# A change to a kernel

A Trainium2 kernel in Tile. Each change is traced through the code before it is run; then its result is given, and at the end why.

## The inputs

From the reference program:

~~~python
D_MODEL = 1024
BATCH = 1
SEQ = 512
DEPTH = 1
MEM_LEN = 256
D_MIX = D_MODEL
D_DIFF = D_MIX // 2
D_HGRN = D_MIX // 4
D_XMEM = D_MIX // 4
H_DIFF = 4
DH_DIFF = D_DIFF // (2 * H_DIFF)
H_HGRN = 4
DK_HGRN = D_HGRN // H_HGRN
H_XMEM = 4
DH_XMEM = D_XMEM // H_XMEM
D_IN_PROJ = 3 * D_DIFF + 5 * D_HGRN + D_XMEM
Q_BLOCK = 128
HGRN_CHUNK = 16
N_EXPERTS = 32
TOP_K = 4
D_EXPERT = D_MODEL
SWIGLU_ALPHA = 1.702
SWIGLU_LIMIT = 7.0
MOE_BLOCK = 256
NORM_EPS = 1e-5
kernel_name = "hybrid_diffattn_hgrn2_memxattn_moe_encoder"
_first_inputs = setup_inputs
_narrow_inputs = setup_inputs
~~~

The reference program's inputs, by name, type and shape:

~~~text
x: float32 [1, 512, 1024]
mem: float32 [1, 256, 1024]
w_in: float32 [1, 1024, 3072]
lam_q1: float32 [1, 64]
lam_k1: float32 [1, 64]
lam_q2: float32 [1, 64]
lam_k2: float32 [1, 64]
diff_norm_w: float32 [1, 128]
hgrn_lb_fwd: float32 [2, 256]
hgrn_lb_bwd: float32 [2, 256]
hgrn_norm_w: float32 [1, 256]
w_mem_kv: float32 [1, 1024, 512]
w_o: float32 [1, 1024, 1024]
ln1_g: float32 [1, 1024]
ln1_b: float32 [1, 1024]
router_w: float32 [1, 1024, 32]
router_b: float32 [1, 32]
w_gate_up: float32 [1, 32, 1024, 2048]
b_gate_up: float32 [1, 32, 2048]
w_down: float32 [1, 32, 1024, 1024]
b_down: float32 [1, 32, 1024]
ln2_g: float32 [1, 1024]
ln2_b: float32 [1, 1024]
~~~

## The kernel

This version passes the check below. Parts that the changes do not touch are left out, as marked.

~~~python
import math
from contextlib import ExitStack
import concourse.bass as bass
import concourse.tile as tile
from concourse import mybir
from concourse.bass import ds
from concourse._compat import with_exitstack
F32 = mybir.dt.float32
F32R = mybir.dt.float32r
BF16 = mybir.dt.bfloat16
I32 = mybir.dt.int32
U32 = mybir.dt.uint32
AF = mybir.ActivationFunctionType
OP = mybir.AluOpType
AX = mybir.AxisListType
PSUM = bass.MemoryType.PSUM
DRAM = bass.MemoryType.DRAM
T, D, P = 512, 1024, 128
NT, KD = T // P, D // P
E, TOPK = 32, 4
BIG = 8192
# ... lines 22 to 27 stand in the diff
EPS = 1e-5
@with_exitstack
def tile_encoder_layer(ctx: ExitStack, tc: tile.TileContext, a, out, dbg=None, stage=9):
    nc = tc.nc
    dbg = dbg or {}
    def dump(name, ap):
        if name in dbg:
            nc.sync.dma_start(dbg[name], ap)
    def raw_ap(t, off, dims):
        return bass.AP(tensor=t.tensor, offset=t.offset + off, ap=dims)
    def rsqrt_newton(y, v, tmp, scale=1.0, one=True):
        nc.vector.tensor_scalar(tmp, v, scale, EPS, op0=OP.mult, op1=OP.add)
        nc.vector.tensor_scalar(v, v, -0.5 * scale, -0.5 * EPS, op0=OP.mult, op1=OP.add)
        nc.vector.tensor_scalar(tmp.bitcast(I32), tmp.bitcast(I32), 1, None, op0=OP.logical_shift_right)
        nc.vector.tensor_scalar(y.bitcast(I32), tmp.bitcast(I32), -1.0, float(0x5f3759df), op0=OP.mult, op1=OP.add)
        for _ in range(3):
            if one:
                nc.vector.scalar_tensor_tensor(tmp, y, y, v, op0=OP.mult, op1=OP.mult)
            else:
                nc.vector.tensor_mul(tmp, y, y)
                nc.vector.tensor_mul(tmp, tmp, v)
            nc.vector.scalar_tensor_tensor(y, tmp, 1.5, y, op0=OP.add, op1=OP.mult)
    def layer_norm(row, w, gb):
        nc.vector.bn_aggr(w[:, 12:14], w[:, 0:12].rearrange("p (c s) -> p c s", s=6))
        rsqrt_newton(w[:, 15:16], w[:, 13:14], w[:, 16:17])
        nc.vector.scalar_tensor_tensor(row, row, w[:, 12:13], gb[:, 0, :], op0=OP.subtract, op1=OP.mult)
        nc.vector.scalar_tensor_tensor(row, row, w[:, 15:16], gb[:, 1, :], op0=OP.mult, op1=OP.add)
    cst = ctx.enter_context(tc.tile_pool(name="cst", bufs=1))
    dram = ctx.enter_context(tc.tile_pool(name="dram", bufs=1, space=DRAM))
    right, late, mid, left = ExitStack(), ExitStack(), ExitStack(), ExitStack()
    ab = right.enter_context(tc.tile_pool(name="ab", bufs=1, side="right"))
# ... lines 59 to 62 left out
    ps = psx.enter_context(tc.tile_pool(name="ps", bufs=1, space=PSUM))
    def s8(name, shape, dt=F32):
        return ab.tile(shape, dt, name=name, tag="s8", bufs=6)
    def x8(name, shape, dt=F32):
        return lx.tile(shape, dt, name=name, tag="x8", bufs=3)
    def s4(name, shape, dt=F32):
        return ab.tile(shape, dt, name=name, tag="s4", bufs=7)
    def x4(name, shape, dt=F32):
        return lx.tile(shape, dt, name=name, tag="x4", bufs=2)
    def t2(name):
        return ab.tile([P, T], F32, name=name, tag="t2", bufs=5)
    def bank(shape, name="gen"):
        return ps.tile(shape, F32, name=name, tag="gen", bufs=gen)
    M = 256
    ms = s8("ms", [P, KD, M])
    def chunk(c, pool=None, bufs=3, first=False):
        res = []
        pool = pool or pa
        for u in range(2):
            if first:
                nc.sync.dma_start(ms[:, 4 * u:4 * u + 4, :], a["memT"][4 * u:4 * u + 4].rearrange("k p t -> p k t"))
            r = (s4("raw", [P, 4, 256]) if c == 13 else
                 pool.tile([P, 4, 256], F32, name="raw", tag="raw", bufs=3 if bufs == 3 else 1))
            nc.sync.dma_start(r, a["wp"][c][:, 1024 * u:1024 * u + 1024].rearrange("p (k n) -> p k n", k=4))
            res.append([r, pool, bufs])
# ... lines 88 to 91 left out
    def split(w, us=(0, 1)):
        for i in us:
            r, pool, bufs = w[i]
            wh = pool.tile([P, 4, 256], F32R, name="wh", tag="wh", bufs=bufs)
            wl = pool.tile([P, 4, 256], F32R, name="wl", tag="wl", bufs=bufs)
            split_into(wh, wl, r)
            w[i] = (wh, wl)
        return w
    def split_into(wh, wl, r):
        nc.scalar.activation(wh, r, AF.Copy)
        nc.vector.tensor_sub(wl, r, wh.bitcast(F32))
    y_dram = dram.tile([T * TOPK, D], F32, name="y_dram")
    def clear():
        zero = s4("zero", [P, D])
        nc.gpsimd.memset(zero, 0.0)
        for i in range(T * TOPK // P):
            nc.sync.dma_start(raw_ap(y_dram, i * P * D, [[D, P], [1, D]]), zero)
            yield
    clears = clear()
    w12 = chunk(12, first=True)
    w13 = chunk(13)
    xr = []
    for i in range(2):
        xr.append(s8("xr", [P, 4, T]))
        nc.sync.dma_start(xr[i], a["xT"][4 * i:4 * i + 4].rearrange("k p t -> p k t"))
# ... lines 117 to 119 left out
    ident = cst.tile([P, P], F32, name="ident")
    nc.vector.tensor_scalar(ident, pj, 0.0, None, op0=OP.is_equal)
    before = lx.tile([P, P], BF16, name="before")
    nc.vector.tensor_scalar(before, pj, 0.0, None, op0=OP.is_gt)
    rws = lx.tile([P, KD, 2, E], F32, name="rws")
    nc.gpsimd.dma_start(rws[:, :, 1, :], raw_ap(a["router_w"], 0, [[E, P], [P * E, KD], [1, E]]))
    rbias = lx.tile([P, E], F32, name="rbias")
    nc.gpsimd.dma_start(rbias, raw_ap(a["router_b"], 0, [[0, P], [1, E]]))
    lnT = lx.tile([P, 2, KD], F32, name="lnT")
    nc.gpsimd.dma_start(lnT, a["ln1T"])
    one1 = ab.tile([P, P], F32, name="one1")
    nc.vector.memset(one1, 1.0)
    lamv = t2("lamv")[:, 0:256].rearrange("p (a b) -> p a b", a=4)
    for i, n in enumerate(("lam_q1", "lam_k1", "lam_q2", "lam_k2")):
        nc.gpsimd.dma_start(lamv[:, i, :], raw_ap(a[n], 0, [[0, P], [1, 64]]))
    lbr = ab.tile([P, 2, 4], F32, name="lbr")
    for i, n in enumerate(("hgrn_lb_fwd", "hgrn_lb_bwd")):
        for r in range(2):
            nc.gpsimd.dma_start(lbr[64 * i:64 * i + 64, r, :], raw_ap(a[n], 256 * r, [[1, 64], [64, 4]]))
    nw = ab.tile([P, 3], F32, name="nw")
    nc.gpsimd.dma_start(nw[:, 0:1], raw_ap(a["diff_norm_w"], 0, [[1, P], [1, 1]]))
    nc.gpsimd.dma_start(nw[:, 1:3], raw_ap(a["hgrn_norm_w"], 0, [[1, P], [P, 2]]))
    xh = px.tile([P, KD, T], F32R, name="xh", tag="xh", bufs=1)
    xl = px.tile([P, KD, T], F32R, name="xl", tag="xl", bufs=1)
    def split_x(ks):
        for k in ks:
            src = xr[k // 4][:, k % 4, :]
            nc.scalar.activation(xh[:, k, :], src, AF.Copy)
            nc.vector.tensor_sub(xl[:, k, :], src, xh[:, k, :].bitcast(F32))
    def three(p, xh, xl, wh, wl, first, last=False):
        nc.tensor.matmul(p, xh, wh, start=first, stop=False)
        nc.tensor.matmul(p, xl, wh, start=False, stop=False)
        nc.tensor.matmul(p, xh, wl, start=False, stop=last)
    def chan(w, j, xh=xh, xl=xl, n=T):
        p = ps.tile([P, T], F32, name="mm", tag="mm", bufs=MM)
        s = slice(j * P, (j + 1) * P)
        for k in range(KD):
# ... lines 157 to 160 left out
            nc.tensor.matmul(p[:, :n], wl[:, c, s], xh[:, k, :], start=False, stop=(k == KD - 1))
        return p
    def tok(w, tt, xh=xh, xl=xl, p=None):
        p = ps.tile([P, 2, 256], F32, name="mm", tag="mm", bufs=MM) if p is None else p
        for i in range(2):
            s = slice((tt + i) * P, (tt + i + 1) * P)
            for k in range(KD):
# ... lines 168 to 171 left out
                nc.tensor.matmul(p[:, i, :], xh[:, k, s], wl[:, c, :], start=False, stop=(k == KD - 1))
        return p
    s12 = lx.tile([P, 2, E], F32, name="s12")
    def router_sums():
        for c in range(2):
            nc.vector.tensor_mul(rws[:, :, c, :], rws[:, :, 1, :], lnT[:, c, :].unsqueeze(2).to_broadcast([P, KD, E]))
        p = bank([P, 2 * E])
        for k in range(KD):
            nc.tensor.matmul(p, one1, rws[:, k].rearrange("p c e -> p (c e)"), start=(k == 0), stop=(k == KD - 1))
# ... lines 181 to 184 left out
    mh, ml = s8("mh", [P, KD, M], F32R), s8("ml", [P, KD, M], F32R)
    with tc.manual_schedule(engines={e.engine for e in (nc.tensor, nc.vector, nc.scalar)}):
        pk = [ps.tile([P, T], F32, name="mm", tag="mm", bufs=MM) for j in range(2)]
        for u in range(2):
            k4 = slice(4 * u, 4 * u + 4)
            split_into(mh[:, k4, :], ml[:, k4, :], ms[:, k4, :])
            wh, wl = split(w12, (u,))[u]
            for j in range(2):
                s = slice(j * P, (j + 1) * P)
# ... lines 194 to 198 left out
        for j in range(2):
            nc.scalar.activation(mkT[:, j, :], pk[j][:, 0:M], AF.Copy)
# ... lines 201 to 233 left out
    def proj_tok(c, dst, d0=0, fn=AF.Copy):
        w = split(chunk(c))
        for tt in (0, 2):
# ... lines 237 to 312 left out
    def levels():
# ... lines 314 to 318 left out
        for l in range(6):
            m = 1 << l
            Kz = s8("Kz", [P, 4, T])
            for i in range(2):
                nc.scalar.activation(halves(Kz, m)[:, :, i, :], halves(K, m)[:, :, i, :], AF.Copy,
                                     scale=kmask[:, i:i + 1])
# ... lines 325 to 337 left out
    def hgrn_head(h):
# ... lines 339 to 362 left out
        for i in range(2):
            base = own[:, 0:T]
            dst = bass.AP(tensor=base.tensor, offset=base.offset + i * T + (1 - i) * P,
# ... lines 366 to 379 left out
        for tt in range(NT):
# ... lines 381 to 397 left out
    def diff_scores(h, qt):
# ... lines 399 to 403 left out
        for m in range(2):
# ... lines 405 to 409 left out
            nc.vector.tensor_tensor_reduce(out=e, in0=p, in1=bias[0][:, o:o + T], op0=OP.add, op1=OP.max,
                                           scale=1.0, scalar=-3.0e38, accum_out=st[:, m:m + 1])
# ... lines 412 to 504 left out
    for i in range(n + lag + 2):
# ... lines 506 to 511 left out
        if 0 <= i - 2 < n:
            h, qt = units[i - 2]
            diff_transpose(h, qt, es.pop(i - 2))
            if qt == NT - 1:
                diff_values(h)
                rms(catd[:, :, h, :], 128, slice(4 * h, 4 * h + 4))
# ... lines 518 to 529 left out
    ps = psx.enter_context(tc.tile_pool(name="ps2", bufs=1, space=PSUM, reuse_waits="tile"))
    pb1 = mid.enter_context(tc.tile_pool(name="pb1", bufs=1, reuse_waits="tile"))
    wos = [split(chunk(14 + c, pb1, 4)) for c in range(2)]
    cTh = px.tile([P, KD, T], F32R, name="cTh", tag="xh", bufs=1)
    cTl = px.tile([P, KD, T], F32R, name="cTl", tag="xl", bufs=1)
    def cat_t(k):
        p = bank([P, NT, P])
        for tt in range(NT):
            src = (catd[:, tt, k, :] if k < 4 else catg[:, tt, (k - 4) * P:(k - 3) * P] if k < 6 else
                   catm[:, tt, 2 * (k - 6):2 * (k - 6) + 2, :].rearrange("p h d -> p (h d)"))
            nc.tensor.transpose(p[:, tt, :], src, ident)
        pf = p.rearrange("p a b -> p (a b)")
        sc = dnw if k < 4 else nw[:, 1 + k - 4:2 + k - 4] if k < 6 else 1.0
        nc.scalar.activation(cTh[:, k, :], pf, AF.Copy, scale=sc)
        nc.vector.scalar_tensor_tensor(cTl[:, k, :], pf, sc, cTh[:, k, :].bitcast(F32), op0=OP.mult, op1=OP.subtract)
# ... lines 545 to 547 left out
    gb = x8("gb", [P, 2, D])
    nc.scalar.dma_start(gb[:, 0, :], raw_ap(a["ln1_g"], 0, [[0, P], [1, D]]))
    nc.scalar.dma_start(gb[:, 1, :], raw_ap(a["ln1_b"], 0, [[0, P], [1, D]]))
    hs = []
    for i in range(2):
        hs.append(x8("hs", [P, 2, D]))
        nc.scalar.dma_start(hs[i], raw_ap(a["x"], 2 * i * P * D, [[D, P], [P * D, 2], [1, D]]))
    lnt = cst.tile([P, NT, 20], F32, name="lnt")
    h_dram = dram.tile([T, D], F32, name="h_dram")
# ... lines 557 to 573 left out
    wrow = cst.tile([P, KD], F32, name="wrow")
    nc.gpsimd.iota(wrow, pattern=[[P, KD]], base=0, channel_multiplier=1, allow_small_or_imprecise_dtypes=True)
    wrow2 = cst.tile([P, KD], F32, name="wrow2")
    nc.gpsimd.tensor_scalar(wrow2, wrow, 2.0, None, op0=OP.mult)
    cur = cst.tile([P, 1], F32, name="cur")
    nc.vector.memset(cur, 0.0)
    posm = cst.tile([P, NT, E], F32, name="posm")
    R = cst.tile([P, NT, E, 3], F32, name="R")
    sel = cst.tile([P, NT, E], BF16, name="sel")
    hT, rt_w = {}, {}
    def transposed(tt, u):
        if u == 0:
            hT[tt] = x4("hT", [P, KD, P])
        p = bank([P, 4, P])
        for k in range(4):
            nc.tensor.transpose(p[:, k, :], hs[tt // 2][:, tt % 2, (4 * u + k) * P:(4 * u + k + 1) * P], ident)
        nc.scalar.activation(hT[tt][:, 4 * u:4 * u + 4, :], p, AF.Copy)
    def statistics(tt):
        w = lnt[:, tt, :]
        nc.vector.bn_aggr(w[:, 12:14], w[:, 0:12].rearrange("p (c s) -> p c s", s=6))
        rsqrt_newton(w[:, 15:16], w[:, 13:14], w[:, 16:17])
        nc.vector.tensor_scalar(w[:, 18:19], w[:, 12:13], -1.0, None, op0=OP.mult)
        nc.vector.tensor_mul(w[:, 17:18], w[:, 18:19], w[:, 15:16])
    def normed(tt):
        ht, w = hs[tt // 2][:, tt % 2, :], lnt[:, tt, :]
        nc.scalar.activation(ht[:, 512:D], ht[:, 512:D], AF.Identity, bias=w[:, 17:18], scale=w[:, 15:16])
        nc.gpsimd.tensor_mul(ht[:, 512:D], ht[:, 512:D], gb[:, 0, 512:D])
        nc.gpsimd.tensor_add(ht[:, 512:D], ht[:, 512:D], gb[:, 1, 512:D])
        nc.vector.scalar_tensor_tensor(ht[:, 0:512], ht[:, 0:512], w[:, 12:13], gb[:, 0, 0:512],
                                       op0=OP.subtract, op1=OP.mult)
        nc.vector.scalar_tensor_tensor(ht[:, 0:512], ht[:, 0:512], w[:, 15:16], gb[:, 1, 0:512],
                                       op0=OP.mult, op1=OP.add)
        nc.gpsimd.dma_start(h_dram[tt * P:(tt + 1) * P, :], ht)
    b3 = [P, TOPK, E]
    def over_k(dst, t):
        nc.vector.tensor_reduce(dst, t.rearrange("p k e -> p e k"), axis=AX.X, op=OP.add)
    def best_four(tt):
        p = bank([P, E])
        for k in range(KD):
            nc.tensor.matmul(p, hT[tt][:, k, :], rws[:, k, 0, :], start=(k == 0), stop=(k == KD - 1))
# ... lines 614 to 616 left out
        nc.vector.scalar_tensor_tensor(lg, s12[:, 0, :], lnt[:, tt, 18:19], p, op0=OP.mult, op1=OP.add)
        nc.vector.scalar_tensor_tensor(lg, lg, lnt[:, tt, 15:16], s12[:, 1, :], op0=OP.mult, op1=OP.add)
# ... lines 619 to 621 left out
        nc.vector.tensor_scalar(sm[:, 0:1], best[:, 0:1], -1.0, None, op0=OP.mult)
# ... lines 623 to 630 left out
    def positions(tt):
# ... lines 632 to 636 left out
        nc.vector.scalar_tensor_tensor(posm[:, tt, :], p, 1.0, dense, op0=OP.add, op1=OP.mult)
        nc.vector.tensor_scalar(posm[:, tt, :], posm[:, tt, :], -1.0, None, op0=OP.add)
    def gates(tt):
        eq, _, g4, sm = rt_w[tt]
        nc.vector.reciprocal(sm[:, 1:2], sm[:, 1:2])
        nc.vector.tensor_scalar(g4, g4, sm[:, 1:2], None, op0=OP.mult)
        nc.vector.tensor_mul(eq[:, 1], eq[:, 0], g4.unsqueeze(2).to_broadcast(b3))
        over_k(R[:, tt, :, 2], eq[:, 1])
        nc.vector.tensor_mul(eq[:, 1], eq[:, 0], ik.unsqueeze(2).to_broadcast(b3))
        over_k(R[:, tt, :, 1], eq[:, 1])
        nc.vector.tensor_scalar(R[:, tt, :, 1], R[:, tt, :, 1], itok[:, 1, tt:tt + 1], None, op0=OP.add)
        nc.vector.tensor_copy(R[:, tt, :, 0], itok[:, 0, tt:tt + 1].to_broadcast([P, E]))
    def counts():
        p = bank([P, E])
        for tt in range(NT):
# ... lines 652 to 668 left out
    def places(tt):
        if tt == 0:
            x0.extend(ps.tile([P, 4, P], F32, name="x0", tag="x0", bufs=2) for i in range(2))
        o = o0[tt] = lx.tile([P, P], F32, name="o0", tag="o0", bufs=2)
        nc.vector.tensor_tensor(o, islot, posm[:, tt, 0:1].to_broadcast([P, P]), op=OP.is_equal)
    def rows_of_first(tt, u):
        o = o0[tt]
        for k in range(4 * u, 4 * u + 4):
            nc.tensor.matmul(x0[k // 4][:, k % 4, :], hs[tt // 2][:, tt % 2, k * P:(k + 1) * P], o,
                             start=(tt == 0 and k % 4 == 0), stop=(tt == NT - 1 and k % 4 == 3))
    right.close()
    MR, MO = 7, 4
    F = D
    WGU = a["w_gate_up"].rearrange("l e d f -> (l e d) f")
    mb = ctx.enter_context(tc.tile_pool(name="mb", bufs=1, side="right", reuse_waits="tile"))
    mr = ctx.enter_context(tc.tile_pool(name="mr", bufs=1, side="right", reuse_waits="tile"))
    pb2 = mid.enter_context(tc.tile_pool(name="pb2", bufs=1, side="right", reuse_waits="tile"))
# ... lines 686 to 692 stand in the diff
        if isinstance(r, tuple):
            for c in range(2):
                nc.sync.dma_start(r[c], src[:, c, :])
        else:
            nc.sync.dma_start(r.rearrange("p (c f) -> p c f", c=2), src)
        return r
    for c in (16, 17):
        r = raw_mr()
        nc.sync.dma_start(r, a["wp"][c])
        wos.append([[r[:, 1024 * u:1024 * u + 1024].rearrange("p (k n) -> p k n", k=4), pb2, 4] for u in range(2)])
    braw = raw_mr()
    BB = ((0, 2 * F, a["b_gate_up"]), (64, F, a["b_down"]))
    for r, n, src in BB:
        for i in range(2):
            nc.scalar.dma_start(braw[r + 32 * i:r + 32 * i + 32, 0:n], raw_ap(src, 0, [[n, E], [1, n]]))
    early = {("gu", 0, k): load("gu", 0, k, raw_mr()) for k in range(4)}
    for c in (("gu", 0, 4), ("gu", 1, 0)):
        early[c] = load(*c, raw_mr())
    bb = mb.tile([P, 2 * F], F32R, name="bb")
    def biases():
        for r, n, _ in BB:
            nc.scalar.activation(bb[r:r + 64, 0:n], braw[r:r + 64, 0:n], AF.Copy)
            lo = slice(r + 32, r + 64)
            nc.gpsimd.tensor_sub(bb[lo, 0:n], braw[lo, 0:n], bb[lo, 0:n].bitcast(F32))
        early["gu", 1, 1] = load("gu", 1, 1, raw_mr())
    ps_o = {}
    def w_o(tt, c2):
        p = ps_o[tt, c2] = ps.tile([P, 2, 256], F32, name="mm", tag="mm", bufs=MM)
        for i in range(2):
            for j, k in enumerate(korder):
                wh, wl = wos[2 * c2 + i][k // 4]
                c = k % 4
                s = slice(tt * P, (tt + 1) * P)
                nc.tensor.matmul(p[:, i, :], cTh[:, k, s], wh[:, c, :], start=(j == 0), stop=False)
                nc.tensor.matmul(p[:, i, :], cTl[:, k, s], wh[:, c, :], start=False, stop=False)
                nc.tensor.matmul(p[:, i, :], cTh[:, k, s], wl[:, c, :], start=False, stop=(j == KD - 1))
    def resid(tt, c2):
        p, ht = ps_o.pop((tt, c2)), hs[tt // 2][:, tt % 2, :]
        s = slice(c2 * 512, c2 * 512 + 512)
        nc.vector.scalar_tensor_tensor(ht[:, s], ht[:, s], ALPHA, p.rearrange("p a b -> p (a b)"),
                                       op0=OP.mult, op1=OP.add)
        nc.vector.bn_stats(lnt[:, tt, 6 * c2:6 * c2 + 6], ht[:, s])
# ... lines 735 to 784 left out
    mo = ctx.enter_context(tc.tile_pool(name="mo", bufs=1, side="right", reuse_waits="tile"))
    def whigh(r):
        wh, wl = (mo.tile([P, 2 * F], F32R, name="w" + n, tag="w" + n, bufs=3) for n in "hl")
        r = [(t, wh[:, F * i:F * i + t.shape[1]], wl[:, F * i:F * i + t.shape[1]])
             for i, t in enumerate(r if isinstance(r, tuple) else (r,))]
        for t, h, _ in r:
            nc.scalar.activation(h, t, AF.Copy)
# ... lines 792 to 796 left out
    def wsplit(r):
        return wlow(whigh(r))
    xg2 = [mo.tile([P, D], F32, name="xg%d" % i) for i in range(2)]
    for t in xg2:
        nc.gpsimd.memset(t, 0.0)
    def raw_mo(i):
        last = i >= MO - 2
        return mo.tile([P, 2 * F], F32, name="wr", tag="wr%d" % last, bufs=2 if last else MO - 2)
    for k in range(MO):
        if k == MO - 2:
            early["gu", 0, 0] = [wsplit(early["gu", 0, 0])]
        early["gu", 1, k + 2] = load("gu", 1, k + 2, raw_mo(k))
# ... lines 809 to 815 left out
    split1 = {1: whigh(early["gu", 0, 1])}
    best_four(3)
    normed(3)
    split1[2] = whigh(early["gu", 0, 2])
# ... lines 820 to 831 left out
    late.close()
    mz = ctx.enter_context(tc.tile_pool(name="mz", bufs=1, reuse_waits="tile"))
    WGU2 = a["w_gate_up"].rearrange("l e d (c f) -> (l e d c) f", c=2)
    WDN = a["w_down"].rearrange("l e f d -> (l e f) d")
    hi, lo = (mz.tile([P, KD, P], F32R, name="xT0" + n, tag="xT0" + n, bufs=1) for n in "hl")
    for u in range(2):
        s = slice(4 * u, 4 * u + 4)
        nc.scalar.activation(hi[:, s, :], x0[u], AF.Copy)
        nc.vector.tensor_sub(lo[:, s, :], x0[u], hi[:, s, :].bitcast(F32))
    xT = {0: (hi, lo)}
    order.__exit__(None, None, None)
# ... lines 843 to 854 stand in the diff
            nc.tensor.matmul(p[:, 0:3], oh[:, tt, :], rcols(tt), start=(tt == 0), stop=(tt == NT - 1))
        r = mz.tile([P, 2], F32, name="slot", tag="slot" + z, bufs=6)
        it, iy = (mz.tile([P, 1], I32, name="slot" + n, tag="slot" + n + z, bufs=6) for n in "ty")
        itf, g = r[:, 0:1], r[:, 1:2]
        nc.vector.tensor_scalar(itf, p[:, 0:1], float(BIG), None, op0=OP.add)
        nc.vector.tensor_copy(it, itf)
        nc.vector.tensor_scalar(iy, p[:, 1:2], float(BIG), None, op0=OP.add)
        nc.vector.tensor_copy(g, p[:, 2:3])
        return it, iy, g, itf
    def tpair(name):
        return tuple(mz.tile([P, KD, P], F32R, name=name + n, tag=name + n, bufs=1) for n in "hl")
    def thalf(src, dst, u):
        (hi, lo), s = dst, slice(4 * u, 4 * u + 4)
        p = mp.tile([P, 4, P], F32, name="pt", tag="pt", bufs=2)
        for k in range(4):
            nc.tensor.transpose(p[:, k, :], src[:, (4 * u + k) * P:(4 * u + k + 1) * P], ident)
        nc.scalar.activation(hi[:, s, :], p, AF.Copy)
        nc.vector.tensor_sub(lo[:, s, :], p, hi[:, s, :].bitcast(F32))
    def tsplit(src, name):
        dst = tpair(name)
        for u in range(2):
            thalf(src, dst, u)
        return dst
    def gather(it, i):
        xg = xg2[i % 2]
        nc.gpsimd.indirect_dma_start(out=xg, out_offset=None, in_=h_dram[:, :],
                                     in_offset=bass.IndirectOffsetOnAxis(ap=it[:, :1], axis=0),
                                     bounds_check=T - 1, oob_is_err=False)
# ... lines 883 to 905 stand in the diff
        return mp.tile([P, 2, 512], F32, name="yy", tag="yy", bufs=1)
    def gate(p):
        pv = p.rearrange("p b (f u) -> p (b f) u", u=2)
        glu = mz.tile([P, F], F32, name="glu", tag="glu", bufs=1)
        nc.vector.tensor_scalar(glu, pv[:, :, 0], 7.0, None, op0=OP.min)
        return glu
    def sigmoid(glu):
        sg = mz.tile([P, F], F32, name="sg", tag="sg", bufs=1)
        nc.scalar.activation(sg, glu, AF.Sigmoid, scale=1.702)
        return sg
    def linear(p):
        pv = p.rearrange("p b (f u) -> p (b f) u", u=2)
        lin = mz.tile([P, F], F32, name="lin", tag="lin", bufs=1)
        nc.vector.tensor_scalar(lin, pv[:, :, 1], 7.0, -7.0, op0=OP.min, op1=OP.max)
        return lin
    def act(glu, sg, lin, eng):
        eng.tensor_mul(glu, glu, sg)
        nc.vector.scalar_tensor_tensor(glu, lin, 1.0, glu, op0=OP.add, op1=OP.mult)
        return glu
    def flat(p):
        return p.rearrange("p a b -> p (a b)")
    def banks(p):
        return [p[:, b, :] for b in range(p.shape[1])]
    def store(p, iy, g):
        y = mz.tile([P, D], F32, name="y", tag="y", bufs=2)
        nc.scalar.activation(y, p, AF.Copy, scale=g)
        scatter(y, iy)
    def keep(p, g, tags, bufs):
        h, l = (mz.tile([P, D], F32R, name=t, tag=t, bufs=bufs) for t in tags)
        s = [slice(512 * b, 512 * b + 512) for b in range(2)]
        for b in range(2):
            nc.scalar.activation(h[:, s[b]], p[b], AF.Copy, scale=g)
        for b in range(2):
            nc.vector.scalar_tensor_tensor(l[:, s[b]], p[b], g, h[:, s[b]].bitcast(F32), op0=OP.mult, op1=OP.subtract)
# ... lines 940 to 943 left out
    def onehot(match):
        o = mz.tile([P, P], F32R, name="oneh", tag="oneh", bufs=3)
        nc.vector.tensor_tensor(o, erow.to_broadcast([P, P]), match.to_broadcast([P, P]), op=OP.is_equal)
        return o
    def expert_slots(e, oh):
        return slots(oh, lambda tt: R[:, tt, e, :])
    def mz2(*tags):
        return tuple(mz.tile([P, F], F32, name=t, tag=t, bufs=n) for t, n in tags)
    tc.no_sync_barrier()
    n = nc.values_load(ntrip, min_val=0, max_val=15)
    with tc.For_i(0, n, 1):
# ... lines 955 to 957 left out
        tmp = mz.tile([P, F], F32, name="lin", tag="lin", bufs=1)[:, 0:NT * 3 * E]
        tmp = tmp.rearrange("p (t c e) -> p t c e", t=NT, c=3)
        widx = cst.tile([P, 3, KD], I32, name="widx")
        nc.vector.tensor_scalar(s1, cend, cur, None, op0=OP.is_gt)
        nc.vector.scalar_tensor_tensor(s1, cum, cur, s1, op0=OP.is_le, op1=OP.mult)
# ... lines 963 to 967 left out
        nc.vector.tensor_scalar(ei[:, 1:2], ei[:, 1:2], 128.0, 128.0, op0=OP.mult, op1=OP.add)
        nc.vector.tensor_scalar(ei[:, 2:3], ei[:, 0:1], float(D), None, op0=OP.mult)
        nc.vector.tensor_scalar(widx[:, 2, :], wrow, ei[:, 2:3], None, op0=OP.add)
        for c in range(2):
            nc.vector.tensor_scalar(ei[:, 3:4], ei[:, 2:3], 2.0, float(c), op0=OP.mult, op1=OP.add)
# ... lines 973 to 976 left out
        nc.vector.tensor_mul(tmp[:, :, 0, :], posm, sb)
        nc.vector.tensor_reduce(pe, tmp[:, :, 0, :], axis=AX.X, op=OP.add)
        nc.vector.tensor_scalar(pe, pe, ei[:, 1:2], None, op0=OP.subtract)
        nc.vector.tensor_mul(tmp.rearrange("p t c e -> p t e c"), R,
                             s1.unsqueeze(1).unsqueeze(3).to_broadcast([P, NT, E, 3]))
        nc.vector.tensor_reduce(Re, tmp, axis=AX.X, op=OP.add)
        def rows(w, c, k):
            wi = mz.tile([P, 1], I32, name="wi", tag="wi", bufs=2)
            nc.vector.tensor_copy(wi, widx[:, c, k:k + 1])
            wl = mz.tile([P, D], F32R, name="y", tag="y", bufs=2)
            wh = mz.tile([P, D], F32R, name="y", tag="y", bufs=2)
            r = mz.tile([P, D], F32, name="sg", tag="sg", bufs=1)
            nc.gpsimd.indirect_dma_start(out=r, out_offset=None, in_=w,
                                         in_offset=bass.IndirectOffsetOnAxis(ap=wi[:, :1], axis=0),
                                         bounds_check=w.shape[0] - 1, oob_is_err=False)
            nc.scalar.activation(wh, r, AF.Copy)
            nc.vector.tensor_sub(wl, r, wh.bitcast(F32))
            return wh, wl
        it, iy, g, _ = slots(slot_map(pe), lambda tt: Re[:, tt, :])
        xr = tsplit(gather(it, 0), "xT1")
        oneh = onehot(ei[:, 0:1])
        p = hh()
# ... lines 999 to 1011 stand in the diff
    early[("gu", 0, 7)] = load("gu", 0, 7, mz2(("glu", 1), ("lin", 1)))
    early[("gu", 1, 2 + MO)] = load("gu", 1, 2 + MO, mz2(("y", 2), ("y", 2)))
    seq = [(kind, e - d, k) for e in range(E + 1) for kind, d, n in (("gu", 0, KD), ("dn", 1, 4))
           for k in range(n) if 0 <= e - d < E]
    sub = {}
    for k in split1:
        sub["gu", 0, k] = wlow(split1[k])
        del early["gu", 0, k]
# ... lines 1020 to 1025 stand in the diff
            early[c] = load(*c, raw())
    def ahead():
# ... lines 1028 to 1036 stand in the diff
    def prepare(e, part):
# ... lines 1038 to 1048 stand in the diff
                store(flat(py[e]), sl[e][1], sl[e][2])
            else:
                yl.append(keep(banks(py[e]), sl[e][2], ("lin", "sg"), 1))
        if part == 1:
# ... lines 1053 to 1067 stand in the diff
        if k in (0, 1, 5, 6):
            c, b = k // 5, k % 5
            r, s = 32 * c, slice(512 * b, 512 * b + 512)
# ... lines 1071 to 1077 stand in the diff
    order = tc.manual_schedule(engines={nc.sync.engine, *busy})
    order.__enter__()
    for e in range(E):
        ph[e] = hh()
        for k in range(KD):
            if e or k:
                ahead()
            gu_rows(ph[e], xT[e], k, 0, sub.pop(("gu", e, k)))
# ... lines 1086 to 1101 stand in the diff
                for c, n in enumerate(("ln2_g", "ln2_b")):
                    nc.sync.dma_start(xg2[0][32 * c:32 * c + 1, :], raw_ap(a[n], 0, [[D, 1], [1, D]]))
            if e == E - 2 and k == 7:
# ... lines 1105 to 1115 stand in the diff
            py[e - 1] = yy()
        for k in range(4):
            z = e == E - 1
            if k == 0:
                glu[e] = gate(ph[e])
            if k == 1:
                lin[e] = linear(ph[e])
            if e > 0:
                ahead()
            if k == 0:
                sg[e] = sigmoid(glu[e])
            if k == 1:
# ... lines 1128 to 1245 stand in the diff
    a = {n: np.ascontiguousarray(i[n]) for n in _INS}
    w = a.pop("w_in")[0]
    dq, dk, dv, hq, ff, fb, hi, hg, mq = np.split(w, np.cumsum([512, 512, 512, 256, 256, 256, 256, 256]), axis=1)
    fs = np.stack([ff.reshape(D, 4, 64), fb.reshape(D, 4, 64)], axis=2).reshape(D, 512)
    cols = np.concatenate([hq, fs, hg, hi, dq, dk, dv, mq, a.pop("w_mem_kv")[0], a.pop("w_o")[0]], axis=1)
    n = cols.shape[1] // 256
    a["wp"] = np.ascontiguousarray(cols.reshape(KD, P, n, 256).transpose(2, 1, 0, 3).reshape(n, P, KD * 256))
    a["xT"] = np.ascontiguousarray(a["x"][0].T.reshape(KD, P, T))
    a["ln1T"] = np.ascontiguousarray(np.stack([a[n].reshape(KD, P).T for n in ("ln1_g", "ln1_b")], axis=1))
    a["memT"] = np.ascontiguousarray(a.pop("mem")[0].T.reshape(KD, P, -1))
    return a
_INS = ['x', 'mem', 'w_in', 'lam_q1', 'lam_k1', 'lam_q2', 'lam_k2', 'diff_norm_w', 'hgrn_lb_fwd', 'hgrn_lb_bwd',
        'hgrn_norm_w', 'w_mem_kv', 'w_o', 'ln1_g', 'ln1_b', 'router_w', 'router_b', 'w_gate_up', 'b_gate_up',
        'w_down', 'b_down', 'ln2_g', 'ln2_b']
def kernel(**inputs):
# ... lines 1261 to 1265 left out
    for name, v in layouts({n: _np.asarray(inputs[n]) for n in _INS}).items():
        arrays[f"in_{name}_dram"] = v
        aps[name] = nc.dram_tensor(f"in_{name}_dram", v.shape, mybir.dt.from_np(v.dtype), kind="ExternalInput").ap()
    out = nc.dram_tensor("out_0_dram", (1, T, D), F32, kind="ExternalOutput").ap()
# ... lines 1270 to 1273 left out
~~~

## The check

Each version is built for the chip and then run in the instruction-level simulator with its race detector on. The run must end, and the outputs must be finite and agree with the reference within bounds. A version can fail by a data race, a semaphore race, a deadlock, NaN or inf, wrong values, a read of memory that it has not written, or a refusal by the build. The simulator fills memory that was never written with NaN and refuses most reads of bytes that still belong to an earlier tile. Tile gives a tile its slot at its first write; tiles of one tag take their slots in the order in which the code first writes them, while other ready work may be reordered; a deadlock over slots is found when the kernel is built.

## Change 1, to the kernel above

~~~diff
--- before.py
+++ after.py
@@ -22,6 +22,7 @@
 MM, GEN = 2, 6
 MULS = "pp"
 FT = 2
+PAIRS = (7, 11, 13, 15, 19, 21, 23, 27, 29)
 KPE, PL = (0, 0, 0, 1), (1, 1, 1, 1)
 LAM_INIT = 0.8 - 0.6 * math.exp(-0.3 * 0)
 ALPHA = 2.0 ** 0.25
@@ -686,7 +687,9 @@
     def raw_mr():
         return mr.tile([P, 2 * F], F32, name="wr", tag="wr", bufs=MR)
     def load(kind, e, k, r):
-        if kind == "gu":
+        if kind == "h":
+            src = raw_ap(h_dram, 2 * k * P * D, [[D, P], [P * D, 2], [1, D]])
+        elif kind == "gu":
             src = WGU[e * D + k * P:e * D + (k + 1) * P, :].rearrange("p (c f) -> p c f", c=2)
         else:
             src = raw_ap(a["w_down"], (e * F + 2 * k * P) * D, [[D, P], [P * D, 2], [1, D]])
@@ -843,12 +846,15 @@
     tc.no_sync_barrier()
     psx.close()
     mp = ctx.enter_context(tc.tile_pool(name="mp", bufs=1, space=PSUM))
-    def slot_map(pos):
-        oh = mz.tile([P, NT, P], F32, name="oh", tag="oh", bufs=2)
+    pairs = []
+    def slot_map(pos, u=0):
+        if u == 0:
+            pairs.append(mz.tile([P, NT, 2, P], F32R, name="oh", tag="oh", bufs=1))
+        oh = pairs[-1][:, :, u, :]
         b3 = [P, NT, P]
         nc.vector.tensor_tensor(oh, islot.unsqueeze(1).to_broadcast(b3), pos.unsqueeze(2).to_broadcast(b3),
                                 op=OP.is_equal)
-        return oh
+        return oh.bitcast(F32)
     def slots(oh, rcols, z=""):
         p = mp.tile([P, 512], F32, name="pt", tag="pt", bufs=2)
         for tt in range(NT):
@@ -883,23 +889,23 @@
         return xg
     nraw = [0]
     def raw():
-        i = nraw[0] % (MR + MO)
+        i = nraw[0]
         nraw[0] += 1
-        return raw_mo(i - MR) if i >= MR else raw_mr()
+        return raw_mr() if i >= LAP * (MR + MO) or i % (MR + MO) < MR else raw_mo(i % (MR + MO) - MR)
     def products(sums, w):
         for i, n in ((0, 2), (1, 1)):
-            for p, s, x, first in sums:
+            for p, s, x, first, last in sums:
                 for j in range(n):
-                    nc.tensor.matmul(p, x[j], w[i][:, s], start=(first and i + j == 0), stop=False)
+                    nc.tensor.matmul(p, x[j], w[i][:, s], start=(first and i + j == 0), stop=(last and i == 1))
     def gu_rows(p, xT, k, b0, w):
-        products([(p[:, b0 + i, :], slice(512 * i, 512 * i + 512), [t[:, k, :] for t in xT], k == 0)
+        products([(p[:, b0 + i, :], slice(512 * i, 512 * i + 512), [t[:, k, :] for t in xT], k == 0, False)
                   for i in range(w[0].shape[1] // 512)], w)
     def dn_rows(p, aT, f0, w):
         products([(p[b], slice(u * D + 512 * b, u * D + 512 * b + 512), [t[:, f0 + u, :] for t in aT],
-                   f0 + u == 0) for u in range(w[0].shape[1] // D) for b in range(2)], w)
-    def add_bias(p, oneh, r):
+                   f0 + u == 0, f0 + u == KD - 1) for u in range(w[0].shape[1] // D) for b in range(2)], w)
+    def add_bias(p, oneh):
         for b in range(len(p)):
-            nc.tensor.matmul(p[b], oneh[r, :], bb[r, 512 * b:512 * b + 512], start=False, stop=True)
+            nc.tensor.matmul(p[b], oneh[0:64, :], bb[0:64, 512 * b:512 * b + 512], start=False, stop=True)
     def hh():
         return mp.tile([P, 4, 512], F32, name="hh", tag="hh", bufs=1)
     def yy():
@@ -999,13 +1005,12 @@
         for k in range(KD):
             for c in range(2):
                 gu_rows(p, xr, k, 2 * c, rows(WGU2, c, k))
-        add_bias(banks(p), oneh, slice(0, 64))
+        add_bias(banks(p), oneh)
         glu = gate(p)
         aT = tsplit(act(glu, sigmoid(glu), linear(p), nc.vector), "aT")
         p = yy()
         for k in range(KD):
             dn_rows(banks(p), aT, k, rows(WDN, 2, k))
-        add_bias(banks(p), oneh, slice(64, P))
         store(flat(p), iy, g)
     early[("gu", 0, 5)] = load("gu", 0, 5, mz2(("xT1h", 1), ("xT1l", 1)))
     early[("gu", 0, 6)] = load("gu", 0, 6, mz2(("aTh", 1), ("aTl", 1)))
@@ -1020,6 +1025,12 @@
     sub["gu", 0, 0] = early.pop(("gu", 0, 0))[0]
     todo = [c for c in seq if c not in sub]
     rest = [c for c in todo if c not in early]
+    LAP = 4
+    i = todo.index(rest[LAP * (MR + MO)])
+    todo[i:i] = [("h", 0, 0), ("h", 0, 1)]
+    rest = [c for c in todo if c not in early]
+    hrow = {}
+    by_pe = {e for a in PAIRS for e in (a, a + 1)}
     def refill():
         if rest:
             c = rest.pop(0)
@@ -1028,9 +1039,14 @@
         if todo:
             c = todo.pop(0)
             r = early.pop(c)
-            sub[c] = wsplit(r)
+            if c[0] == "h":
+                split_rows(c[2], r)
+            else:
+                sub[c] = wsplit(r)
             if not isinstance(r, tuple):
                 refill()
+            if c[0] == "h":
+                ahead()
     sl, oneh, yl = {}, {}, []
     ohs = {}
     py, ph, glu, sg, lin, aT = {}, {}, {}, {}, {}, {}
@@ -1038,11 +1054,33 @@
         if e >= E:
             return
         if part == 0:
-            ohs[e] = slot_map(posm[:, :, e])
+            ohs[e] = slot_map(posm[:, :, e], (e + 1) % 2 if pairs else 0)
         else:
             sl[e] = expert_slots(e, ohs.pop(e))
-            if e:
+            if e and e not in by_pe:
                 xg[e] = gather(sl[e][0], e)
+    def pick_rows(e, u):
+        if u == 0:
+            for i in (e, e + 1):
+                xT[i] = tpair("xT%d" % (i % 2))
+        for j in range(2):
+            p = mp.tile([P, 512], F32, name="pt", tag="pt", bufs=2)
+            pv = p.rearrange("p (k i s) -> p k i s", k=2, i=2)
+            for k in range(2):
+                c = slice((2 * u + k) * P, (2 * u + k + 1) * P)
+                for tt in range(NT):
+                    nc.tensor.matmul(pv[:, k], hrow[tt][j][:, c], pairs[-1][:, tt], start=(tt == 0), stop=(tt == NT - 1))
+            for i in range(2):
+                dst = xT[e + i][j][:, 2 * u:2 * u + 2, :]
+                if j == 0:
+                    nc.scalar.activation(dst, pv[:, :, i, :], AF.Copy)
+                else:
+                    nc.vector.tensor_copy(dst, pv[:, :, i, :])
+    def split_rows(i, r):
+        t = [mo.tile([P, 2 * F], F32R, name="wr", tag="wr%d" % j, bufs=2) for j in range(2)]
+        split_into(*t, r)
+        for u in range(2):
+            hrow[2 * i + u] = [v[:, u * D:(u + 1) * D] for v in t]
     def finish(e, part):
         if part == 0 and e >= 0:
             if e < E - 2:
@@ -1053,15 +1091,24 @@
             aT[e + 1] = tpair("aT" if e + 1 < E - 1 else "xT0")
         if part > 0:
             thalf(glu[e + 1], aT[e + 1], part - 1)
-    def slab():
-        return raw().rearrange("p (c d) -> p c d", c=2)
     def last_rows(k):
         if k in (4, 5):
             i = k - 4
-            ohl.append(mz.tile([P, NT, P], F32R, name="ohl", tag="oh", bufs=2))
+            if i == 0:
+                t = mz.tile([P, NT, 2, P], F32R, name="oh", tag="oh", bufs=1)
+                ohl.extend([t[:, :, 0, :], t[:, :, 1, :]])
             for tt in range(NT):
                 nc.vector.tensor_scalar(ohl[i][:, tt, :], islot, float(P * tt), sl[E - 2 + i][3],
                                         op0=OP.add, op1=OP.is_equal)
+        if k == 8:
+            t = mz.tile([P, 2, NT, P], F32R, name="glu", tag="glu", bufs=1)
+            gt.extend(t[64:P, j] for j in range(2))
+            p = mp.tile([P, NT, P], F32, name="pt", tag="pt", bufs=2)
+            for tt in range(NT):
+                for r in (64, 96):
+                    nc.tensor.matmul(p[r:r + 32, tt, :], R[:, tt, :, 2], ident, start=True, stop=True)
+            nc.scalar.activation(gt[0], p[64:P], AF.Copy)
+            nc.vector.tensor_sub(gt[1][0:32], p[64:96], gt[0][0:32].bitcast(F32))
         if k < 0:
             one1.append(mz.tile([P, P], F32R, name="oneh", tag="oneh", bufs=3))
             nc.vector.memset(one1[0].bitcast(F32), 1.0)
@@ -1071,7 +1118,7 @@
             p = mp.tile([P, 512], F32, name="pt", tag="pt", bufs=2)
             nc.tensor.matmul(p, one1[0].bitcast(F32)[r:r + 1, :], xg2[0][r:r + 1, s], start=True, stop=True)
             nc.scalar.activation(gb2[c][:, s], p, AF.Copy)
-    ohl, one1, gb2 = [], [], xg2[::-1]
+    ohl, one1, gt, gb2 = [], [], [], xg2[::-1]
     xg = {}
     for _ in range(len(sub)):
         refill()
@@ -1086,16 +1133,16 @@
             if e == 0:
                 if k in (0, 1):
                     prepare(1, k)
-                if k in (4, 5):
-                    prepare(0, k - 4)
+                if k in (2, 3):
+                    prepare(0, k - 2)
+                if k in (5, 6):
+                    prepare(2, k - 5)
             elif k == 0:
                 finish(e - 2, 0)
             elif k in (FT, FT + 1):
                 finish(e - 2, k - FT + 1)
-            if k in (2, 4) and (e > 0 or k == 2):
+            if k in (2, 4) and e > 0:
                 prepare(e + 2, k // 2 - 1)
-            if e == 0 and k == 6:
-                prepare(2, 1)
             if k == 3:
                 oneh[e] = onehot(ie[:, e:e + 1])
             if e == E - 2 and k == 0:
@@ -1105,11 +1152,11 @@
                 last_rows(-1)
             if e == E - 1:
                 last_rows(k)
-            if k in (6, 7) and e + 1 < E and e > 0:
+            if k in (6, 7) and e + 1 < E and e > 0 and e + 1 not in by_pe:
                 if k == 6:
                     xT[e + 1] = tpair("xT%d" % ((e + 1) % 2))
                 thalf(xg[e + 1], xT[e + 1], k - 6)
-        add_bias(banks(ph[e]), oneh[e], slice(0, 64))
+        add_bias(banks(ph[e]), oneh[e])
         if e == 0:
             xT[1] = tsplit(xg[1], "xT1")
         if e > 0:
@@ -1128,118 +1175,129 @@
                 act(glu[e], sg[e], lin[e], nc.gpsimd)
             if e > 0:
                 dn_rows(banks(py[e - 1]), aT[e - 1], 2 * k, sub.pop(("dn", e - 1, k)))
+            if e + 1 in PAIRS:
+                pick_rows(e + 1, k)
             if k == 2 and z:
                 finish(e - 1, 1)
                 finish(e - 1, 2)
-        if e > 0:
-            add_bias(banks(py[e - 1]), oneh[e - 1], slice(64, P))
+                last_rows(8)
     def place(tt, i):
         for b in range(2):
+            s = slice(512 * b, 512 * b + 512)
+            if i == 0:
+                for j, n in ((0, 64), (1, 32)):
+                    nc.tensor.matmul(sums[tt][b], gt[j][0:n, tt, :], bb[64:64 + n, s],
+                                     start=(j == 0 and tt not in HPE), stop=False)
             for j in range(2):
-                nc.tensor.matmul(sums[tt][b], ohl[i][:, tt, :], yl[i][j][:, 512 * b:512 * b + 512],
-                                 start=(i + j == 0), stop=(tt not in last and i + j == 2))
-    def add_pe(tt, k):
+                nc.tensor.matmul(sums[tt][b], ohl[i][:, tt, :], yl[i][j][:, s], start=False,
+                                 stop=(tt not in YPE and i + j == 2))
+    def h_pe(tt):
+        for b in range(2):
+            for i, j in ((0, 0), (0, 1), (1, 0)):
+                nc.tensor.matmul(sums[tt][b], aident[i], hrow[tt][j][:, 512 * b:512 * b + 512],
+                                 start=(i + j == 0), stop=False)
+    def h_row(tt):
+        for j in range(2):
+            nc.vector.scalar_tensor_tensor(ys[tt][0], hrow[tt][j].bitcast(F32), ALPHA, ys[tt][0],
+                                           op0=OP.mult, op1=OP.add)
+    def y_pe(tt, k):
         for b in range(2):
             nc.tensor.matmul(sums[tt][b], ident, ys[tt][k][:, 512 * b:512 * b + 512],
-                             start=False, stop=(k == last[tt]))
-    def add(tt, y):
-        row = hrs[tt]
-        nc.vector.scalar_tensor_tensor(row, row, scales[tt], y, op0=OP.mult, op1=OP.add)
-        scales[tt] = 1.0
-    def add_h(tt):
-        for b in range(2):
-            nc.tensor.matmul(sums[tt][b], aident, hrs[tt][:, 512 * b:512 * b + 512], start=False, stop=False)
+                             start=False, stop=(k == YPE[tt]))
+    def y_row(tt, k, to=0, eng=nc.vector):
+        eng.tensor_add(ys[tt][to], ys[tt][to], ys[tt][k])
     def stats(tt):
-        for c in range(2):
-            nc.vector.bn_stats(lnt[:, tt, 6 * c:6 * c + 6], sums[tt][c])
-    def add_sums(tt):
-        w, row = lnt[:, tt, :], hrs[tt]
+        w, row = lnt[:, tt, :], ys[tt][0]
         for c in range(2):
             s = slice(512 * c, 512 * c + 512)
-            nc.vector.scalar_tensor_tensor(row[:, s], row[:, s], scales[tt], sums[tt][c], op0=OP.mult, op1=OP.add)
-            nc.vector.bn_stats(w[:, 6 * c:6 * c + 6], row[:, s])
-    def norm(tt):
-        w = lnt[:, tt, :]
-        nc.vector.bn_aggr(w[:, 12:14], w[:, 0:12].rearrange("p (c s) -> p c s", s=6))
-        rsqrt_newton(w[:, 15:16], w[:, 13:14], w[:, 16:17])
-        if tt == NT - 1:
-            return
-        nc.vector.scalar_tensor_tensor(w[:, 17:18], w[:, 12:13], -1.0, w[:, 15:16], op0=OP.mult, op1=OP.mult)
+            if tt not in YPE:
+                nc.vector.tensor_add(row[:, s], row[:, s], sums[tt][c])
+            nc.vector.bn_stats(w[:, 6 * c:6 * c + 6], sums[tt][c] if tt in YPE else row[:, s])
+    def norm(tts):
+        for tt in tts:
+            w = lnt[:, tt, :]
+            nc.vector.bn_aggr(w[:, 12:14], w[:, 0:12].rearrange("p (c s) -> p c s", s=6))
+        t = slice(tts[0], tts[-1] + 1)
+        rsqrt_newton(lnt[:, t, 15], lnt[:, t, 13], lnt[:, t, 16], one=False)
+        if tts[0] in FIN:
+            nc.vector.scalar_tensor_tensor(lnt[:, t, 17], lnt[:, t, 12], -1.0, lnt[:, t, 15], op0=OP.mult, op1=OP.mult)
+    def scaled(tt):
+        w, row = lnt[:, tt, :], ys[tt][0]
         for c in range(2):
             s = slice(512 * c, 512 * c + 512)
-            nc.scalar.activation(hrs[tt][:, s], hrs[tt][:, s] if tt < 2 else sums[tt][c], AF.Identity,
+            nc.scalar.activation(row[:, s], sums[tt][c] if tt in YPE else row[:, s], AF.Identity,
                                  bias=w[:, 17:18], scale=w[:, 15:16])
-    def finished(tt, engs):
-        row = hrs[tt]
+    def finished(tt):
+        row = ys[tt][0]
         for c in range(2):
             s = slice(512 * c, 512 * c + 512)
-            if tt == NT - 1:
-                nc.vector.scalar_tensor_tensor(row[:, s], sums[tt][c], lnt[:, tt, 12:13], gb2[0][:, s],
-                                               op0=OP.subtract, op1=OP.mult)
+            if tt in FIN:
+                g, b = FIN[tt][2 * c:2 * c + 2]
+                g.tensor_mul(row[:, s], row[:, s], gb2[0][:, s])
+                b.tensor_add(row[:, s], row[:, s], gb2[1][:, s])
+            else:
+                nc.vector.scalar_tensor_tensor(row[:, s], sums[tt][c] if tt in YPE else row[:, s], lnt[:, tt, 12:13],
+                                               gb2[0][:, s], op0=OP.subtract, op1=OP.mult)
                 nc.vector.scalar_tensor_tensor(row[:, s], row[:, s], lnt[:, tt, 15:16], gb2[1][:, s],
                                                op0=OP.mult, op1=OP.add)
-            else:
-                engs[0].tensor_mul(row[:, s], row[:, s], gb2[0][:, s])
-                engs[1].tensor_add(row[:, s], row[:, s], gb2[1][:, s])
             (nc.scalar if tt == NT - 1 else nc.sync).dma_start(out[0, tt * P:(tt + 1) * P, s], row[:, s])
-    hrs, ys, sums, scales, last = {}, {}, {}, [ALPHA] * NT, {2: 3, 3: 2}
+    ys, HPE, YPE = {}, (2, 3), {3: 3}
+    FIN = {0: (nc.gpsimd,) * 4, 1: (nc.gpsimd,) * 4}
+    aident = [mz.tile([P, P], F32R, name="oneh", tag="oneh", bufs=3) for i in range(2)]
+    nc.scalar.activation(aident[0], ident, AF.Copy, scale=ALPHA)
+    nc.vector.scalar_tensor_tensor(aident[1], ident, ALPHA, aident[0].bitcast(F32), op0=OP.mult, op1=OP.subtract)
     py[E - 1] = [mp.tile([P, 512], F32, name="pt", tag="pt", bufs=2) for b in range(2)]
     for k in range(4):
         ahead()
         if k == 1:
             for tt in range(NT):
-                if tt % 2 == 0:
-                    r = slab()
-                    nc.sync.dma_start(r, raw_ap(h_dram, tt * P * D, [[D, P], [P * D, 2], [1, D]]))
-                    hrs[tt], hrs[tt + 1] = r[:, 0, :], r[:, 1, :]
                 ys[tt] = []
                 for i in range(2):
-                    yr = slab()
+                    yr = (raw_mr() if 2 * tt + i < MR else raw_mo(MO - 2)).rearrange("p (c d) -> p c d", c=2)
                     nc.sync.dma_start(yr, raw_ap(y_dram, (TOPK * tt * P + 2 * i) * D,
                                                  [[TOPK * D, P], [D, 2], [1, D]]))
                     ys[tt] += [yr[:, 0, :], yr[:, 1, :]]
         dn_rows(py[E - 1], aT[E - 1], 2 * k, sub.pop(("dn", E - 1, k)))
-    add_bias(py[E - 1], oneh[E - 1], slice(64, P))
     finish(E - 2, 0)
-    aident = mz.tile([P, P], F32R, name="oneh", tag="oneh", bufs=3).bitcast(F32)
-    nc.vector.tensor_scalar(aident, ident, ALPHA, None, op0=OP.mult)
     p = hh()
     sums = {0: banks(p)[:2], 1: banks(p)[2:], 2: banks(yy())}
-    for tt in range(3):
-        place(tt, 0)
+    place(0, 0)
+    place(1, 0)
+    h_row(0)
+    y_row(0, 1)
+    y_row(0, 3, 2, nc.gpsimd)
+    y_row(0, 2)
+    h_row(1)
+    y_row(1, 1)
     yl.append(keep(py[E - 1], sl[E - 1][2], ("y", "y"), 2))
-    add(0, ys[0][0])
-    add(0, ys[0][1])
-    nc.gpsimd.tensor_add(ys[0][2], ys[0][2], ys[0][3])
     place(0, 1)
     place(1, 1)
-    nc.gpsimd.tensor_add(ys[1][2], ys[1][2], ys[1][3])
-    add(0, ys[0][2])
-    add_sums(0)
+    y_row(1, 3, 2, nc.gpsimd)
+    y_row(1, 2)
+    h_pe(2)
+    place(2, 0)
     place(2, 1)
+    stats(0)
+    stats(1)
+    norm((0, 1))
+    scaled(0)
+    scaled(1)
     sums[3] = [mp.tile([P, 512], F32, name="pt", tag="pt", bufs=2) for b in range(2)]
+    h_pe(3)
     place(3, 0)
     place(3, 1)
-    add_h(2)
-    add_h(3)
-    norm(0)
-    finished(0, (nc.gpsimd, nc.gpsimd))
-    for i in range(3):
-        add(1, ys[1][i])
-    add_sums(1)
-    norm(1)
     for i in range(4):
-        add_pe(2, i)
+        y_pe(3, i)
+    finished(0)
+    for i in range(1, 4):
+        y_row(2, i)
+    finished(1)
     stats(2)
-    nc.gpsimd.tensor_add(ys[3][2], ys[3][2], ys[3][3])
-    for i in range(3):
-        add_pe(3, i)
-    finished(1, (nc.vector, nc.gpsimd))
-    norm(2)
-    finished(2, (nc.gpsimd, nc.gpsimd))
+    norm((2,))
+    finished(2)
     stats(3)
-    norm(3)
-    finished(3, None)
+    norm((3,))
+    finished(3)
     order.__exit__(None, None, None)
 def layouts(i):
     import numpy as np
~~~

### Trace

1. Hunks in order.
- PAIRS: nine odd experts.
- `load`: kind "h" reads `h_dram`.
- `slot_map`: one F32R tile [P,NT,2,P], tag "oh", bufs 1, replaces two [P,NT,P] tiles.
- `raw()`: only `raw_mr` from index 44.
- `products`, `dn_rows`: new stop flag. `add_bias`: rows 0:64 only.
- For_i: no b_down product.
- `todo` gains two "h" items; `ahead` recurses on them.
- `prepare`: gather only outside `by_pe`.
- `pick_rows` (tags pt, xT0/xT1) and `split_rows` (tags wr0/wr1) are new.
- `last_rows`: `ohl` in one "oh" tile; k == 8 builds `gt` in "glu".
- Expert loop: the prepare calls move at e=0.
- Tail: `h_pe`, `h_row`, `y_pe`, `y_row`, paired `norm`, `aident` hi/lo, y loads in 7 mr slots plus one mo slot.

2. Does `slot_map` give each pair the right halves? The For_i body is traced first, so `pairs` is non-empty. `prepare(1,0)` has u=(1+1)%2=0, a new tile. `prepare(0,0)` at k=2 has u=1, read by `expert_slots` at k=3. `prepare(2,0)` at k=5 has u=1 and overwrites the half of expert 0 after that read in the code; Tile tracks the WAR. At e=1, expert 3 opens a new tile, and at e=2 expert 4 fills u=1. Tiles therefore hold (odd, odd+1), and every PAIRS entry is odd. At e=6, k=2, `prepare(8,0)` completes (7,8); `pick_rows(7,·)` runs in the second loop of e=6; the next tile is first written at e=7, k=2. For the last pair, 29 is filled at e=27 and 30 at e=28, and it is picked in the second loop of e=28. Expert 31 leaves half u=1 unwritten, and only u=0 is read, by `slots`. The size is 4·2·128·4 = 4096 bytes, as the two old tiles took.

3. Is `pick_rows` correct in shape and content? `hrow[tt][j][:, c]` is [128 tokens,128], and `pairs[-1][:, tt]` is [128,2,128], both F32R. `pv[:, k]` is [128,2,128], half a 2 KiB bank. The start of k=1 clears bits in the bank, but the k=0 group is complete and its data stays, as the Trainium skill's PSUM page states. The result is h transposed by slot, i=0 for e and i=1 for e+1, matching `xT[e + i]`. One-hot products select hi and lo values unchanged. Unused slots give zeros, finite. ACT reads the j=0 tile and DVE the j=1 tile, on different banks.

4. Do xT slots collide? `pick_rows(7,0)` takes xT1 and xT0 in e=6's second loop, when the gu products of experts 5 and 6 stand earlier on PE. At e=7, k=6,7, expert 8 is skipped by `by_pe`. At e=8, k=6, expert 9 takes xT1 after gu 7. Gathered experts are 1-6, 9, 10, 17, 18, 25, 26 and 31, and each has `xg`. `xT[1]` from `xg[1]` still follows the gather at e=0, k=1.

5. Is `hrow` filled before use? `rest[0]` is gu 1,7. Then dn0 is 1-4, gu2 5-12, dn1 13-16, gu3 17-24, dn2 25-28, gu4 29-36, dn3 37-40, gu5 41-48. `rest[44]` is gu 5,3, so both "h" items are split before gu 5,3, ahead of e=6. The recursive `ahead()` after each "h" still delivers a weight tile per call. `2 * k * P * D` with [[D,P],[P*D,2],[1,D]] puts token tiles 2k and 2k+1 in the two halves, and `hrow[2 * i + u]` agrees.

6. Can slots deadlock? The window is 11 loads. Raws 40-43 have residues 7-10: 40, 41 in wr0 and 42, 43 in wr1. `split_rows` takes one wr0 and one wr1 twice, four slots, after those four have been split; later raws never use mo. Raw 44 (h0) takes the mr slot of 33, and 50 that of 39. Raw 51 is issued when 40 is processed but needs the slot of 44. On the sync queue it waits; loads 41-50 are already ahead of it, and the splits of 41-44 run on ACT and DVE without anything behind it. In general load n+7 needs the split of n, and that needs load n and free wh/wl slots from PE. There is no cycle. The ln2 row DMAs at E-2 stand behind loads needing about four more splits, and are consumed at e=31, far later.

7. Tail loads: y tiles 0-6 use `raw_mr`; the eighth uses `raw_mo(2)`, tag wr1. Its oldest slot holds the lo part of rows 0 and 1. Who releases it? `h_row(1)`, j=1, needing only `ys[1][0]`, loaded earlier on sync. `h_pe(2)` and `h_pe(3)` read the other wr1 tile. `y_pe(3,2)` and `y_pe(3,3)` wait for the eighth load, which does not depend on them. Output DMAs of rows 0 to 2 come later on sync. This closes.

8. Is b_down still counted once? `R[:, tt, :, 2]` is the gate per expert, zero elsewhere; transposed through `ident` it gives [32,128] at partitions 64-95 and again at 96-127. bb rows 64-95 are hi and 96-127 lo. `gt[0][0:64]` gives g_hi·(b_hi+b_lo), and `gt[1][0:32]` gives g_lo·b_hi. This covers overflow slots too, whose For_i product was removed. The two outputs at 64 and 96 are different column tiles in one bank, which the skill's PSUM page allows. `gt` in "glu" is 2·4·128·4 = 4096 bytes, allocated after both `thalf` reads of `glu[31]`. Only partitions 64-127 of `p`, and 64-95 of the lo part, are read, all written.

9. Row tiles: in `place`, K=64 at row 64 and K=32 at row 64 hit one bank in succession. The page warns of concurrent writes from different row tiles. Both use row group 64-95, so they are not disjoint tiles; whether a checker objects to mixed sizes the Trainium skill does not say.

10. Flags. tt 0,1: start at the `gt[0]` product, stop at i+j==2. tt 2,3: start in `h_pe`, called before `place(·,0)`. tt 3 stops at `y_pe(3,3)`. `dn_rows` stops at f0+u==7, i==1, and the first trip starts as before.

11. Sums. Row 0: h hi+lo, y0, y1, y2+y3, then PSUM. Row 1 is the same. Row 2: y0..y3 in the row and h in PSUM. Row 3: all in PSUM. "oneh" bufs 3: `aident` takes the slots of `oneh[30]` and `one1`, both finished by e=31, k=6; `oneh[31]` stays. `sums[3]` follows `keep(py[31])`.

12. `norm((0,1))` uses [P,2] strided views with `one=False`, avoiding a pointer scalar; column 17 is set for 0 and 1, and only `scaled(0)` and `scaled(1)` read it. GpSimd operands in `finished` are all SBUF.

13. Weighing: no fault was traced. The riskiest new access is the eighth y load over an `hrow` slot, closed by `h_row(1)` preceding every dependent use; next come the mixed row tiles of step 9. The forecast is a pass.

Verdict before the run: it passes the check (chance of passing: 82 in 100).

### Result

The version passed the check.

## Why change 1 passed

A near version deadlocked:

~~~text
DeadlockException: Deadlock detected!
Tile glu_13687 (needed by I-13698, InstTensorTensor from kernel.py::1110) is waiting for a slot of tag 'glu' (without tag= or offset=, a tile's tag is its name) of pool 'mz' (bufs=1); all of that tag's slots are held by glu_13686.
Tile pt_13720 (needed by I-13727, InstMatmult from kernel.py::899) is waiting for a slot of tag 'pt' (without tag= or offset=, a tile's tag is its name) of pool 'mp' (bufs=2); all of that tag's slots are held by pt_13688, pt_13719.
[cut]
~~~

From that version to this one (the hunks that bear on the fault; 2 others are left out):

~~~diff
--- before.py
+++ after.py
@@ -1102,9 +1102,10 @@
                                         op0=OP.add, op1=OP.is_equal)
         if k == 8:
-            gt.extend(mz.tile([P, 2, NT, P], F32R, name="glu", tag="glu", bufs=1)[64:P, j] for j in range(2))
+            t = mz.tile([P, 2, NT, P], F32R, name="glu", tag="glu", bufs=1)
+            gt.extend(t[64:P, j] for j in range(2))
             p = mp.tile([P, NT, P], F32, name="pt", tag="pt", bufs=2)
             for tt in range(NT):
                 for r in (64, 96):
-                    nc.tensor.transpose(p[r:r + 32, tt, :], R[:, tt, :, 2], ident)
+                    nc.tensor.matmul(p[r:r + 32, tt, :], R[:, tt, :, 2], ident, start=True, stop=True)
             nc.scalar.activation(gt[0], p[64:P], AF.Copy)
             nc.vector.tensor_sub(gt[1][0:32], p[64:96], gt[0][0:32].bitcast(F32))
~~~

The weak place is the `k == 8` branch of `last_rows`. Both halves of `gt` live in tag "glu" with `bufs=1` and both are read in `place`. One `t = mz.tile([P, 2, NT, P], ...)` holds both, sliced by `gt.extend(t[64:P, j] for j in range(2))`, and it is written only after `finish(e - 1, 1)` and `finish(e - 1, 2)` have read `glu[31]`.

The near version called `mz.tile` inside the generator, so it made two tiles. The copy into `gt[0]` took the only slot (glu_13686). The `tensor_sub` into `gt[1]` needed glu_13687, but it also reads `gt[0]`, and `place` reads `gt[0]` later, so the slot could not be freed first. That is the first tile line of the message.

The second line likely follows. pt_13688 is likely this branch's `p`, still awaited by the stuck `tensor_sub`, and pt_13719 the first bank of `py[E - 1]`. The second bank, pt_13720, then has no slot for the `products` matmul. In the passing version `p` is freed after its two readers.

The deciding rule, one live tile per slot of a tag, comes from the message. Swapping `transpose` for `matmul` in the same branch is not implicated by it; its effect alone was not run.

The trace in hindsight. The forecast was right. Step 8 came nearest to deciding it: it sizes the single `gt` tile at 4096 bytes and places it after both `thalf` reads of `glu[31]`. It never said that two tiles there would block each other, and no step counted the "pt" slots held by `p` and the two banks of `py[E - 1]`. The eighth y load, ranked riskiest, is really closed as step 7 says. Step 9 left open whether a checker objects to the mixed row tiles; the simulator accepted them, and the chip was not run. Step 11's account of `one1` can be checked in the printed code: `last_rows(-1)` stands under `if e == E - 2 and k == 7:`, and its last use is `last_rows(6)` at e=31.

To carry over. When a change keeps several views in a tag with `bufs=1`, check whether the tile call runs once or once per loop item, and whether an earlier tile is still read after the next one's first write. Then count the PSUM tiles that the blocked instruction would hold.
